# A change to a kernel

A Trainium2 kernel in raw Bass. Each change is traced through the code before it is run; then its result is given, and at the end why.

## The inputs

From the reference program:

~~~python
D_MODEL = 1024
BATCH = 1
SEQ = 256
DEPTH = 2
CTX_LEN = 256
GRID_W = 64
MLA_HEADS = 8
QK_NOPE_DIM = 64
QK_ROPE_DIM = 32
QK_HEAD_DIM = QK_NOPE_DIM + QK_ROPE_DIM
V_HEAD_DIM = 64
Q_LORA_RANK = 256
KV_LORA_RANK = 128
MLA_OUT = MLA_HEADS * V_HEAD_DIM
CONV_DIM = 512
CONV_K = 3
IN_SPLITS = [Q_LORA_RANK,
             Q_LORA_RANK + KV_LORA_RANK,
             Q_LORA_RANK + KV_LORA_RANK + QK_ROPE_DIM,
             Q_LORA_RANK + KV_LORA_RANK + QK_ROPE_DIM + CONV_DIM,
             Q_LORA_RANK + KV_LORA_RANK + QK_ROPE_DIM + 2 * CONV_DIM]
D_IN = Q_LORA_RANK + KV_LORA_RANK + QK_ROPE_DIM + 3 * CONV_DIM
KV_COL_START = Q_LORA_RANK
KV_COL_END = Q_LORA_RANK + KV_LORA_RANK + QK_ROPE_DIM
MIX_WIDTH = MLA_OUT + CONV_DIM
D_FF = 2816
N_MOD = 9
ROPE_BASE = 10000.0
EPS = 1e-6
Q_BLOCK = 128
ATTN_SCALE = 1.0 / math.sqrt(QK_HEAD_DIM)
DEPTH_2 = 1
D_MIX = D_MODEL
ML_HEADS = 4
ML_HEAD_DIM = 128
ML_WIDTH = ML_HEADS * ML_HEAD_DIM
HG_HEADS = 4
CONV_W = 3
def setup_inputs(seed=0):
    out = dict(first_inputs(seed))
    for name, value in second_inputs(seed + 1).items():
        if name != "x":
            out[name + "_2"] = value
    return out
def setup_inputs(seed=0):
    import zlib
    import numpy as np
    out = dict(_drawn_inputs(seed))
    spreads = {}
    factors = {'ctx': 3.245,
     'b_ada': 3.037,
     'q_norm_w': 8.0,
     'kv_norm_w': 8.0,
     'norm1_w_2': 2.976,
     'mlstm_norm_w_2': 14.704,
     'hgrn_lb_logits_2': 8.0,
     'hgrn_norm_w_2': 3.113,
     'norm2_w_2': 6.541}
    for name, (base, spread) in spreads.items():
        noise = np.random.default_rng([zlib.crc32(name.encode()), seed]).standard_normal(out[name].shape)
        drawn = base * np.exp(spread * noise) if base else spread * noise
        out[name] = __import__('jax').numpy.asarray(drawn.astype(out[name].dtype))
    for name, factor in factors.items():
        out[name] = (out[name] * factor).astype(out[name].dtype)
    return out
~~~

## The kernel

This version passes the check below. Parts that the changes do not touch are left out, as marked.

~~~python
from contextlib import ExitStack
import numpy as np
import concourse.bass as bass
from concourse import mybir
F32 = mybir.dt.float32
F32R = mybir.dt.float32r
U32 = mybir.dt.uint32
ACT = mybir.ActivationFunctionType
ALU = mybir.AluOpType
AX_X = mybir.AxisListType.X
P = 128
D = 1024
KC = D // P
CTX, LAT = 256, 256
T = CTX + LAT
FF = 2816
FC = FF // P
DEPTH = 2
N_MOD, N_MOD_2 = 9, 6
HEADS, NOPE, ROPE, VD = 8, 64, 32, 64
QK = NOPE + ROPE
QR, KVR = 256, 128
CONV = 512
GRID = 64
ROWS = LAT // GRID
EPS = 1e-6
SCALE = QK ** -0.5
# ... lines 28 to 31 left out
N_SCALED = 3
MH = 4
MSCALE = P ** -0.5
# ... lines 35 to 50 left out
CONSTS, N_CONSTS = _columns(
# ... lines 52 to 70 left out
def sums_before(n):
    return sum(conditions(column) for column in COLUMNS[:n])
COND_STEP = 9
def _column_steps():
    steps = {}
    for name, first in (("10", 3), ("20", 2), ("11", 2)):
        for p in range(first, UP):
            steps[f"up{name}", p] = 1 if p == 2 else 2
        for n in range(18):
            steps[f"down{name}", n] = 1
    for n in range(4, 9):
        steps["in0", n] = 1
    steps["up11", COND_STEP - 2], steps["up11", COND_STEP - 1], steps["up11", COND_STEP] = 1, 0, 0
    for p in range(3, 9):
        steps["up21", p] = 1
    return steps
COLUMN_STEPS = _column_steps()
def _order():
    order, sides = [], iter(SIDE_UNITS)
    order += [next(sides) for _ in range(FIRST_SIDES)]
# ... lines 91 to 106 left out
def _columns_behind():
    behind, n = {}, 0
    for unit in ORDER:
# ... lines 110 to 112 left out
        behind[AT[unit]] = list(range(n, n + sum(counts)))
        n += sum(counts)
    assert n == len(COLUMNS) and COLUMNS[sum(len(behind[at]) for at in range(AT["up11", COND_STEP]))] == ("mod", 0)
    return behind
COLUMNS_BEHIND = _columns_behind()
HEAD_STEPS = [("rope", 0), ("rope", 1)] + [(what, j) for j in range(HEADS // 2) for what in ("key", "query")]
# ... lines 119 to 125 stand in the diff
    "ml_o": lambda w, hg: 3 * w, "hg_g": lambda w, hg: hg + 4 * w}
def build_program(nc, stream, columns_in, cond_in, x_in, ctx2_in, params_in, consts_in, out, until=None):
    with ExitStack() as stack:
        def sb(name, shape):
            return stack.enter_context(nc.sbuf_tensor(name, shape, F32))
        raw = [sb(f"raw{s}", [P, KC, UNIT]) for s in range(RING)]
# ... lines 132 to 157 left out
        arena = sb("arena", [P, 2 * FC, T])
        bank = [stack.enter_context(nc.psum_tensor(f"bank{b}", [P, 512], F32)) for b in range(8)]
        sems = {}
        def sem(name):
            if name not in sems:
                sems[name] = stack.enter_context(nc.semaphore(name))
            return sems[name]
# ... lines 165 to 167 left out
        def const(name, a=0, n=None, rows=P):
            first, width = CONSTS[name]
            held, first = (consts, first) if first < EARLY_CONSTS else (late, first - EARLY_CONSTS)
            return held[0:rows, first + a:first + a + (width - a if n is None else n)]
        ident, ones = const("ident"), const("ones")
# ... lines 173 to 190 left out
        OUT_BANK = (2, 3, 6, 7, 0, 1, 2, 3)
        PAIR_BANKS = ((0, 1), (2, 3), (6, 7))
        ROW_BANK, TURN_BANK = 4, 5
        TURNED_BANK = (6, 7, 0, 1)
# ... lines 195 to 207 left out
        def adds_before(name):
            return sum(adds(other) for other, _, _ in NORMS[:NORM_AT[name]])
        def sum_bank(name):
            return bank[6 if name == "norm10" else SUM_BANK]
        def raw_parts(name, kc=KC):
            return (1 if START[name] else 2) * kc + sum((1 if START[other] else 2) * KC for other in DELAYED[:DELAYED.index(name)])
# ... lines 214 to 236 left out
        def diags_before(name):
            return sum((T - t0) // P for other, _, t0 in NORMS[:NORM_AT[name]] if other not in DELAYED)
        def before_updates(update):
            return KC * (UPDATES.index(update) if update in UPDATES else 3 * DEPTH + 1 + BANKED.index(update) - 3 * DEPTH)
        IN_BANK = (0, 1, 2, 3) + (6, 7, 2, 3) * 3
        ROPE_BANK = (4, 0)
# ... lines 243 to 245 left out
        class Chain:
            def __init__(self, engine, name):
                self.engine, self.sem, self.n = engine, sem(name), 0
            def mark(self, instruction):
                self.n += 1
                instruction.then_inc(self.sem, 1)
                return self.n
            def wait(self, n):
                self.engine.wait_ge(self.sem, n)
            def link(self, instruction):
                self.wait(self.mark(instruction))
        def attention_units(t0):
            return [(2 * pair + s, tc, CTX if tc * P < CTX else T)
                    for pair in range(HEADS // 2) for tc in range(t0 // P, T // P) for s in range(2)]
        latent = arena[:, 0:4, :]
        conv_in = arena[:, 4:12, :]
        q_heads, k_heads = arena[:, 12:21, :], arena[:, 21:29, :]
# ... lines 263 to 269 stand in the diff
        k_raw = arena[:, 2:6, :]
        q_ml = arena[:, 6:8, :].rearrange("p a (b t) -> p (a b) t", b=2)
        k_ml, v_hg = arena[:, 8:12, :], arena[:, 16:20, :]
        V1 = P + 1
        arena_row = arena.rearrange("p a t -> p (a t)")
        v_ml = arena_row[:, 38 * T:38 * T + 4 * MH * V1].rearrange("p (c h v) -> p c h v", c=4, h=MH)
        o_gate = arena[:, 20:22, :].rearrange("p a (b t) -> p (a b) t", b=2)
        g_gate = arena[:, 22:24, :].rearrange("p a (b t) -> p (a b) t", b=2)
        q_hg = arena[:, 24:26, :].rearrange("p a (b t) -> p (a b) t", b=2)
        k_hg = [arena[:, 26:30, :], arena[:, 30:34, :]]
        decay = [arena[:, 34:38, :], arena[:, 12:16, :]]
        hg_scores = arena[:, 0:4, :].rearrange("p h (c t) -> p h c t", c=2)
        hg_ctx_scores = arena[:, 4:6, :]
        hg_rows = arena[:, 24:26, :].rearrange("p a (b c v) -> p (a b) c v", b=2, c=2)
        hg_out = arena[:, 16:18, :].rearrange("p a (b t) -> p (a b) t", b=2)
# ... lines 285 to 293 left out
        ml_decay = [arena[:, 26 + 2 * e:28 + 2 * e, :].rearrange("p a (b t) -> p (a b) t", b=2) for e in range(2)]
        ml_weight = [arena[:, 30 + 2 * e:32 + 2 * e, :].rearrange("p a (b t) -> p (a b) t", b=2) for e in range(2)]
        ml_rows = arena[:, 12:14, :].rearrange("p a (b c v) -> p (a b) c v", b=2, c=2)
        ml_out = arena[:, 14:16, :].rearrange("p a (b t) -> p (a b) t", b=2)
# ... lines 298 to 302 left out
        gate_tmp = [arena[:, 2 + j, :] for j in range(3)]
# ... lines 304 to 310 left out
        V_HALVES = [n for n, (name, _) in enumerate(HALVES_B) if name.endswith("_v")]
# ... lines 312 to 314 left out
        raw_b = [[arena[:, 2 * e + part, 0:LAT] for part in range(2)] for e in range(3)]
        acc_b = [[arena[:, 6 + 2 * e + part, 0:LAT] for part in range(2)] for e in range(3)]
        product_b = [arena[:, 12 + e, 0:LAT] for e in range(3)]
        def later(n):
            return not (isinstance(n, int) and n == 0)
        def spread(j, rows):
            return const("ident", j, 1, rows=rows).broadcast_to([rows, P])
        def lat_valid(direction, c):
            if direction == 0:
                return c * P, LAT
            return 0, (c + 1) * P
        def taps(rows, cols):
# ... lines 327 to 342 left out
        def _(sp):
# ... lines 344 to 374 left out
        def _(pe):
            class At:
                half, turned, norms, delayed, biased = 0, 0, 0, 0, 0
# ... lines 378 to 449 left out
            def sum_squares(name):
                n, t0 = NORM_AT[name], START[name]
                pe.wait_ge(sem("side_done"), At.turned)
# ... lines 453 to 458 left out
            def spread_scale(name):
                pe.wait_ge(sem("rinv_ready"), DELAYED.index(name) + 1)
                for tc in range((T - START[name]) // P):
                    last = nc.tensor.matmul(sum_bank(name)[:, tc * P:(tc + 1) * P], norm_rinv[:, tc:tc + 1].broadcast_to([P, P]),
                                            ident, start=True, stop=True, skip_group_check=True)
# ... lines 464 to 515 left out
            def norm_sum(name):
                n, t0 = NORM_AT[name], START[name]
                pe.wait_ge(sem("side_done"), At.turned)
# ... lines 519 to 533 left out
            def swiglu(name, norm, norm_after):
                f, t0 = FFNS.index(name), START[norm]
                operand = normed(t0, OPERAND_AREA[norm])
                def pair(p):
# ... lines 538 to 546 left out
                    if p == 0:
                        _, last = joint_product(accs, [operand] * 2, await_chunk)
# ... lines 549 to 586 left out
                        split_product(bank[OUT_BANK[2 * j + sub]][:, 0:T - t0], At.half, normed(t0), KC, 0, sub == 0)\
                            .then_inc(sem("acc_ready"), 1)
                if norm_after not in DELAYED:
                    norm_sum(norm_after)
            def mla_and_conv(i):
                tag, t0 = f"mix{i}", CTX if i == DEPTH - 1 else 0
                def await_chunk(part, kc):
# ... lines 594 to 605 stand in the diff
                    if n == 6:
                        pe.wait_ge(sem(f"latent_moved{tag}"), 4)
                    if n >= 8:
                        pe.wait_ge(sem(f"conv_moved{tag}"), n - 7)
                    start = 0 if n in (2, 3) else t0
                    if n in (0, 2):
                        raw_unit(f"norm2{i}", n // 2, [bank[IN_BANK[m]][:, 0:T - start] for m in (n, n + 1)], start,
# ... lines 613 to 617 left out
                    split_product(bank[IN_BANK[n]][:, 0:T - start], At.half, normed(start), KC, 0, n % 2 == 0)\
# ... lines 619 to 631 left out
                w_q = flat[0][:, 0:2 * HEADS * QK].rearrange("p (k n) -> p k n", k=2)
                w_k, w_v = flat[1][:, 0:HEADS * NOPE], flat[1][:, HEADS * NOPE:HEADS * (NOPE + VD)]
                pe.wait_ge(sem(f"latent_ready{tag}"), 3)
                for n, (what, j) in enumerate(HEAD_STEPS):
                    acc = bank[IN_BANK[8 + n % 4]]
                    if n < 4:
                        pe.wait_ge(sem(f"conv_u{tag}"), n + 1)
                    elif HEAD_STEPS[n - 4][0] == "key":
# ... lines 640 to 645 stand in the diff
                            some = slice(q * (T // parts), (q + 1) * (T // parts))
                            last = nc.tensor.matmul(acc[:, some], latent[:, 2, j * P:(j + 1) * P], w_v[:, some], start=True, stop=True,
                                                    skip_group_check=True)
                            if j == q == 0:
                                last.then_inc(unit_begun, 1)
                    elif what == "key":
                        last = nc.tensor.matmul(acc[:, :], w_k[:, j * P:(j + 1) * P], latent[:, 2, :], start=True, stop=True)
                    else:
                        block_ = j if what == "query" else HEADS // 2 + j
                        for c in range(2):
                            last = nc.tensor.matmul(acc[:, 0:T - t0], w_q[:, c, block_ * P:(block_ + 1) * P], latent[:, c, t0:],
                                                    start=c == 0, stop=c == 1)
                            if n == c == 0:
                                last.then_inc(unit_begun, 1)
# ... lines 660 to 666 stand in the diff
                units = attention_units(t0)
                for n in range(len(units) + 3):
                    if n < len(units):
                        hd, tc, keys = units[n]
                        if n >= 3:
                            pe.wait_ge(sem(f"exp{tag}"), n - 2)
                        nc.tensor.matmul(bank[SCORE_BANKS[n % 3]][:, 0:keys], q_heads[0:QK, hd, tc * P:(tc + 1) * P],
                                         k_heads[0:QK, hd, 0:keys], start=True, stop=True).then_inc(sem(f"score{tag}"), 1)
                    m = n - 2
                    if 0 <= m < len(units):
# ... lines 677 to 680 left out
                        for c in range(keys // P):
                            last = nc.tensor.transpose(bank[6 + m % 2][:, c * P:(c + 1) * P],
                                                       probs[:, m % 3, c * P:(c + 1) * P], ident)
# ... lines 684 to 700 left out
            def projections():
# ... lines 702 to 705 left out
                gate, first = joint_product([bank[6][:, :], bank[0][:, 0:LAT]], [normed(0), normed(CTX)], await_chunk, 2)
                gate.then_inc(sem("gate_sum"), 1)
                first.then_inc(sem("projection_sum"), 1)
                def turn(n):
# ... lines 710 to 713 left out
                    for c in range(4):
                        last = nc.tensor.transpose(bank[4][:, c * P:(c + 1) * P], squares[:, m % 2, c * P:(c + 1) * P], ident)
# ... lines 716 to 780 left out
                        last = nc.tensor.matmul(bank[2][:, at:at + MH], u_rows[d][:, c * P:(c + 1) * P], const("ident", 0, MH, rows=MH),
                                                start=True, stop=True)
                    for b in range(2):
                        at = 2 * 4 * MH + MH * (2 * d + b)
                        last = nc.tensor.matmul(bank[2][:, at:at + MH], floor_rows[d][:, b * P:(b + 1) * P], const("ident", 0, MH, rows=MH),
                                                start=True, stop=True)
# ... lines 787 to 874 left out
        def _(act):
# ... lines 876 to 886 left out
            def side(b):
# ... lines 888 to 890 left out
                nc.scalar.activation(side_row[:, :], bank[ROW_BANK][:, 0:UNIT], ACT.Copy).then_inc(sem("side_row"), 1)
# ... lines 892 to 909 left out
            def delayed_norm(name, first, second, third):
# ... lines 911 to 918 left out
                nc.scalar.activation(norm_rms[:, 0:(T - t0) // P], sum_bank(name)[:, 0:(T - t0) // P], ACT.Sqrt, bias=const("eps"),
                                     scale=1.0 / D).then_inc(sem("rms_ready"), 1)
# ... lines 921 to 926 left out
                nc.scalar.activation(norm_scale[:, t0:], sum_bank(name)[:, 0:T - t0], ACT.Copy).then_inc(sem("scale_moved"), 1)
# ... lines 928 to 932 left out
                for kc in range(KC + 1):
# ... lines 934 to 936 left out
                    if kc == 5:
                        act.wait_ge(sem("bias_sum"), k + 1)
                        nc.scalar.activation(side_row[:, :], bank[BIAS_BANK][:, 0:UNIT], ACT.Copy).then_inc(sem("bias_row"), 1)
                convert(third, 0)
            def modulate(name, kc):
# ... lines 942 to 947 left out
                if kc > 0:
                    act.wait_ge(sem("h_lat_ready"), h_before(name) + kc)
                    own.wait(own.n - (1 if kc < KC and t0 == 0 else 0))
                    nc.scalar.activation(hi(kc - 1)[:, t0:], scaled[:, (kc - 1) % N_SCALED, t0:], ACT.Copy).then_inc(sem("h_high"), 1)
            def norm(name, squared=0, then=None):
# ... lines 953 to 957 left out
                nc.scalar.activation(norm_rms[:, 0:(T - t0) // P], bank[SUM_BANK][:, 0:(T - t0) // P], ACT.Sqrt, bias=const("eps"),
                                     scale=1.0 / D).then_inc(sem("rms_ready"), 1)
# ... lines 960 to 963 left out
                for kc in range(KC + 1):
# ... lines 965 to 968 left out
                    if kc > 0:
                        act.wait_ge(sem("h_lat_ready"), h_before(name) + kc)
                        own.wait(own.n - (1 if kc < KC and t0 == 0 else 0))
                        nc.scalar.activation(areas[OPERAND_AREA[name]][0](kc - 1)[:, t0:], squares[:, (kc - 1) % 4, t0:], ACT.Copy)\
                            .then_inc(sem("h_high"), 1)
            def swiglu(name, norm_name, norm_after):
# ... lines 975 to 978 left out
                def delayed_silu(p=0):
# ... lines 980 to 983 left out
                    own.wait(own.n)
                    last.then_inc(sem("silu_ready"), 1)
                def high(p, j):
                    act.wait_ge(sem("pair_moved"), p + (UP * f + 4))
                    nc.scalar.activation(hidden_parts(name, p)[0][:, t0:], squares[:, j, t0:], ACT.Copy).then_inc(sem("hidden_high"), 1)
# ... lines 989 to 1036 left out
            def mla_and_conv(i):
                tag, t0 = f"mix{i}", CTX if i == DEPTH - 1 else 0
                delayed_norm(f"norm2{i}", *(AT[f"in{i}", j] for j in range(3)))
                for n in range(16):
# ... lines 1041 to 1048 left out
                    if 4 <= c < 12:
                        act.wait_ge(sem(f"conv_sum{tag}"), c - 3)
                        nc.scalar.activation(conv_in[:, c - 4, t0:], bank[IN_BANK[c]][:, 0:T - t0], ACT.Copy)\
                            .then_inc(sem(f"conv_moved{tag}"), 1)
                    if n == 9:
                        for j, width in ((0, QR), (1, KVR)):
                            first = t0 if j == 0 else 0
                            act.wait_ge(sem(f"latent_norm_sum{tag}"), j + 1)
                            nc.scalar.activation(latent_rms[:, j, first:], bank[j][:, 0:T - first], ACT.Sqrt, bias=const("eps"),
                                                 scale=1.0 / width).then_inc(sem(f"latent_rms{tag}"), 1)
                for n, (what, j) in enumerate(HEAD_STEPS):
                    if what == "key":
                        continue
# ... lines 1062 to 1069 stand in the diff
                    elif what == "query":
                        for s in range(2):
                            nc.scalar.activation(q_heads[0:NOPE, 2 * j + s, t0:], acc[NOPE * s:NOPE * (s + 1), 0:T - t0],
                                                 ACT.Copy, scale=SCALE).then_inc(sem(f"query_moved{tag}"), 1)
                    else:
                        nc.scalar.activation(values[:, j, :], acc[:, :], ACT.Copy).then_inc(sem(f"query_moved{tag}"), 1)
                convert(AT[f"out{i}", 0], 0)
# ... lines 1077 to 1080 left out
                for n in range(len(units) + 2):
                    if n in CONV_STEPS[i]:
                        c = CONV_STEPS[i].index(n)
                        act.wait_ge(sem(f"conv_gated{tag}"), c + 1)
                        nc.scalar.activation(h_hi[:, 4 + c, t0:], squares[:, c, t0:], ACT.Copy).then_inc(sem(f"conv_high{tag}"), 1)
# ... lines 1086 to 1094 left out
                    if m >= 0:
# ... lines 1096 to 1099 left out
                        nc.scalar.activation(probs_turned[:, m % 4, 0:keys], bank[6 + m % 2][:, 0:keys], ACT.Copy)\
                            .then_inc(sem(f"prob_turned_moved{tag}"), 1)
                out_product(f"out{i}", f"norm3{i}", AT[f"up2{i}", 0])
            def gate_rows():
                act.wait_ge(sem("gate_abs"), 1)
                own.link(nc.scalar.activation(gate_tmp[0], gate_tmp[0], ACT.Exp, scale=-1.0))
                nc.scalar.activation(gate_tmp[0], gate_tmp[0], ACT.Ln, bias=const("ones", 0, 1)).then_inc(sem("gate_log"), 1)
            def move(n):
                name, c = HALVES_B[n]
                act.wait_ge(sem("projection_sum"), n + 1)
                acc = bank[n % 4]
                if name == "ml_q":
                    last = nc.scalar.activation(q_raw[:, c, :], acc[:, 0:LAT], ACT.Copy)
                elif name == "ml_k":
                    last = nc.scalar.activation(k_raw[:, c, :], acc[:, :], ACT.Copy)
                elif name in ("hg_zf", "hg_zb"):
                    d = int(name == "hg_zb")
                    own.mark(nc.scalar.activation(decay[d][:, c, :], acc[:, :], ACT.Sigmoid))
                    last = nc.scalar.activation(k_hg[d][:, c, :], acc[:, :], ACT.Sigmoid, scale=-1.0)
                elif name == "hg_q":
                    last = nc.scalar.activation(q_hg[:, c, :], acc[:, 0:LAT], ACT.Silu)
                elif name.endswith("_v"):
# ... lines 1122 to 1124 left out
                    last = nc.scalar.activation(squares[:, m % 2, :], acc[:, :], ACT.Copy)
# ... lines 1126 to 1130 left out
            def projections():
                act.wait_ge(sem("bound_logits"), 1)
                for k in range(2):
                    own.link(nc.scalar.activation(bounds[:, k, :, :], small[:, 56:64].rearrange("p (d c) -> p d c", d=2), ACT.Sigmoid,
                                                  scale=-1.0 if k else 1.0))
                nc.scalar.activation(small[:, 33:34], bounds[:, 0, 0, 0:1], ACT.Copy).then_inc(sem("bounds"), 1)
                for n in range(len(HALVES_B) + 2):
# ... lines 1138 to 1141 left out
                    if n - 2 in V_HALVES:
                        m = V_HALVES.index(n - 2)
                        act.wait_ge(sem("value_turned"), m + 1)
                        target, scale = (v_ml[:, :, m, 0:P], 1.0) if m < 4 else (v_hg[:, :, m % 4 * P:(m % 4 + 1) * P], MSCALE)
# ... lines 1146 to 1149 left out
                    if n in DECAY_STEPS:
                        own.wait(own.n)
                        d, pair = divmod(DECAY_STEPS.index(n), 2)
                        for cc in (2 * pair, 2 * pair + 1):
                            nc.scalar.activation(decay[d][:, cc, :], decay[d][:, cc, :], ACT.Identity, bias=bounds[:, 0, d, cc:cc + 1],
                                                 scale=bounds[:, 1, d, cc:cc + 1]).then_inc(sem("decays"), 1)
                    silu = n - (len(HALVES_B) - 2)
                    if 0 <= silu < 3:
                        act.wait_ge(sem("qk_conv"), 8)
                        what = (q_ml, k_ml[:, 0:2, :], k_ml[:, 2:4, :])[silu]
                        nc.scalar.activation(what, what, ACT.Silu).then_inc(sem("conv_silu"), 1)
            def hgrn():
                def blocks(a, size):
                    return a.rearrange("p h (n two b) -> p h n two b", two=2, b=size)
                for level in range(LEVELS + 1):
# ... lines 1165 to 1170 left out
                    for merged, sources, half_of, what in ((q, hg_queries, (1, 0), "query"), (k, hg_keys, (0, 1), "key")):
                        act.wait_ge(sem(f"hg_{what}_updated"), level + 1)
# ... lines 1173 to 1175 left out
                        own.wait(own.n)
                        last.then_inc(sem(f"hg_{what}_merged"), 1)
                for hd in range(MH):
# ... lines 1179 to 1181 left out
                    nc.scalar.activation(hg_ctx_scores[:, hd % 2, :], bank[hd][:, :], ACT.Copy).then_inc(sem("hg_ctx_moved"), 1)
# ... lines 1183 to 1190 left out
                own.wait(own.n)
                nc.scalar.activation(hg_sums, hg_sums, ACT.Sqrt, bias=const("eps"), scale=1.0 / P).then_inc(sem("hg_rms"), 1)
            def mlstm():
                act.wait_ge(sem("u_cols"), 1)
                nc.scalar.activation(small[:, 40:56], small[:, 40:56], ACT.Exp).then_inc(sem("ml_floor"), 1)
                def decays(n):
# ... lines 1197 to 1207 left out
                    own.wait(own.n)
# ... lines 1209 to 1220 left out
                own.wait(own.n)
                nc.scalar.activation(ml_sums, ml_sums, ACT.Sqrt, bias=const("eps"), scale=1.0 / P).then_inc(sem("ml_rms"), 1)
# ... lines 1223 to 1229 left out
            def num_out(n):
                hd, d = n // 2, n % 2
                if d == 0:
# ... lines 1233 to 1237 left out
                    own.wait(own.n)
# ... lines 1239 to 1244 left out
            def high(part, hd):
                act.wait_ge(sem(f"{part}_gated"), hd + 1)
                source, chunk = (hg_out, hd) if part == "hg" else (ml_out, MH + hd)
                nc.scalar.activation(h_hi[:, chunk, CTX:], source[:, hd, :], ACT.Copy).then_inc(sem("out_high"), 1)
            def conv_ffn():
# ... lines 1250 to 1262 left out
                def high(p, j):
                    act.wait_ge(sem("product_b"), p + 4)
                    nc.scalar.activation(hidden_hi[:, p, CTX:], product_b[j], ACT.Copy).then_inc(sem("hidden_high"), 1)
# ... lines 1266 to 1304 left out
        def _(dve):
# ... lines 1306 to 1314 left out
            def side(b):
# ... lines 1316 to 1318 left out
                turned = bank[TURN_BANK][:, 0:64].rearrange("p (q n c) -> p n q c", q=2, c=2)[:, 0:n]
                bias = param("b_ada0", 2 * j, 2 * n).rearrange("p (n q) -> p n q", q=2).unsqueeze(3).broadcast_to([P, n, 2, 2])
                nc.vector.tensor_tensor(mods[0][:, 2 * j:2 * (j + n), :].rearrange("p (n q) c -> p n q c", q=2),
                                        turned, bias, ALU.add).then_inc(sem("side_done"), 1)
# ... lines 1323 to 1368 left out
            def add_square(name, kc):
# ... lines 1370 to 1372 left out
                nc.vector.tensor_tensor(square_sum[:, t0:], square_sum[:, t0:], squares[:, kc % 4, t0:], ALU.add).then_inc(sem("square_added"), 1)
            def delayed_norm(name, first, second, third):
# ... lines 1375 to 1392 left out
                for kc in range(KC + 2):
# ... lines 1394 to 1398 left out
                    if 1 <= kc <= KC:
                        dve.wait_ge(sem("h_scaled"), before + kc)
                        s, b = modulation(name, kc - 1, 0)
                        target = scaled[:, (kc - 1) % N_SCALED, CTX:]
                        nc.vector.tensor_scalar(target, target, s, b, ALU.mult, ALU.add).then_inc(sem("h_lat_ready"), 1)
# ... lines 1404 to 1417 left out
            def norm(name, then=None):
# ... lines 1419 to 1437 left out
                for kc in range(KC + 2):
                    if kc < KC:
                        if split and kc >= 4:
                            dve.wait_ge(sem("h_ready"), before + kc - 3)
                        target = squares[:, kc % 4, t0:] if split else h[:, kc, t0:]
                        nc.vector.tensor_tensor(target, x[:, kc, t0:], factor, ALU.mult).then_inc(sem("h_scaled"), 1)
                    if 1 <= kc <= KC:
                        dve.wait_ge(sem("h_scaled"), before + kc)
                        s, b = modulation(name, kc - 1, 0)
                        target = squares[:, (kc - 1) % 4, CTX:] if split else h[:, kc - 1, CTX:]
# ... lines 1448 to 1456 left out
            def swiglu(name, norm_name):
# ... lines 1458 to 1467 left out
                def delayed_product(p=0):
# ... lines 1469 to 1474 left out
                    own.wait(own.n)
# ... lines 1476 to 1507 left out
            def update_chunk(name, kc, t0):
                dve.wait_ge(sem("acc_ready"), KC * BANKED.index(name) + kc + 1)
                acc = bank[OUT_BANK[kc]]
# ... lines 1511 to 1559 left out
            def mla_and_conv(i):
                tag, t0 = f"mix{i}", CTX if i == DEPTH - 1 else 0
                def delayed_latents(u=0):
                    dve.wait_ge(sem(f"latent_sum{tag}"), 2 * u + 2)
                    for sub in range(2):
                        c, first = 2 * u + sub, t0 if u == 0 else 0
                        target = latent[:, c, :] if c < 3 else q_heads[:, HEADS, :]
                        own.link(nc.vector.tensor_tensor(target[:, first:], bank[c][:, 0:T - first], norm_scale[:, first:], ALU.mult))
                        dve.wait_ge(sem("bias_moved"), DELAYED.index(f"norm2{i}") + 1)
                        for which, a, b in (((1, 0, CTX),) if first == 0 else ()) + ((0, CTX, T),):
                            last = nc.vector.tensor_scalar(target[:, a:b], target[:, a:b], delayed_bias[u][sub][which], None, ALU.add)
                            own.mark(last) if which else None
                        own.wait(own.n)
                        last.then_inc(sem(f"latent_moved{tag}"), 1)
                def latent_norm(j):
                    first = t0 if j == 0 else 0
                    dve.wait_ge(sem(f"latent_rms{tag}"), j + 1)
                    own.link(nc.vector.reciprocal(latent_rinv[:, j, first:], latent_rms[:, j, first:]))
                    for c, w in ((0, param(f"q_norm{i}", 0, 1)), (1, param(f"q_norm{i}", 1, 1))) if j == 0 else \
                            ((2, param(f"kv_norm{i}")),):
# ... lines 1580 to 1602 stand in the diff
                    nc.vector.tensor_tensor(conv_in[:, 4 + c, t0:], conv_in[:, 4 + c, t0:], bank[IN_BANK[12 + c]][:, 0:T - t0], ALU.mult)\
                        .then_inc(sem(f"conv_u{tag}"), 1)
                delayed_norm(f"norm2{i}", *(AT[f"in{i}", j] for j in range(3)))
                for n in range(17):
                    if n in (2, 3):
                        delayed_latents(n - 2)
                    if 3 < n < 15:
                        convert(AT[f"in{i}", (n + 1) // 2], (n + 1) % 2)
                    columns(f"in{i}", n)
                    if n == 9:
                        rope(0)
                    if n in (10, 12):
                        latent_norm((n - 10) // 2)
# ... lines 1616 to 1627 stand in the diff
                for n in range(len(units) + 3):
                    if n < len(units):
                        keys = units[n][2]
                        dve.wait_ge(sem(f"score{tag}"), n + 1)
                        nc.vector.tensor_reduce(small[:, n % 4:n % 4 + 1], bank[SCORE_BANKS[n % 3]][:, 0:keys],
                                                axis=AX_X, op=ALU.max, negate=True).then_inc(sem(f"negmax{tag}"), 1)
                    m = n - 1
                    if 0 <= m < len(units):
                        keys = units[m][2]
                        dve.wait_ge(sem(f"exp{tag}"), m + 1)
                        own.link(nc.vector.reciprocal(small[:, 16 + m % 4:17 + m % 4], small[:, 8 + m % 4:9 + m % 4]))
# ... lines 1639 to 1641 left out
                    if 0 <= m < len(units) and m % 2:
                        hd, tc, _ = units[m]
# ... lines 1644 to 1646 left out
                        own.link(nc.vector.tensor_copy(high, out_))
# ... lines 1648 to 1661 left out
            def gate_rows(part):
                g, log_f, forward, backward = squares[:, 3, :], gate_tmp[0], gate_tmp[1], gate_tmp[2]
                sums = [forward[0:MH, :], backward[0:MH, :]]
                u_back = arena[0:MH, 43, :]
# ... lines 1666 to 1669 left out
                elif part == 1:
                    dve.wait_ge(sem("gate_log"), 1)
                    own.link(nc.vector.scalar_tensor_tensor(log_f, g, 0.0, log_f, ALU.min, ALU.subtract))
                elif part == 2:
                    own.mark(nc.vector.tensor_copy(sums[0], log_f[32:32 + MH, :]))
                    own.mark(nc.vector.tensor_copy(segments(sums[1], False), segments(log_f[96:96 + MH, :], True)))
                    own.link(nc.vector.tensor_copy(segments(u_back, False), segments(g[64:64 + MH, :], True)))
                elif part == 3:
                    for d in range(2):
                        own.link(nc.vector.tensor_tensor_scan(sums[d], sums[d], sums[d], 0.0, ALU.add, ALU.bypass))
                elif part == 4:
                    own.mark(nc.vector.tensor_tensor(u_rows[0], g[0:MH, :], sums[0], ALU.subtract))
                    own.link(nc.vector.tensor_tensor(u_back, u_back, sums[1], ALU.subtract))
# ... lines 1683 to 1689 left out
                else:
# ... lines 1691 to 1694 left out
                    own.wait(own.n)
                    nc.vector.memset(small[:, 39:40], 0.0).then_inc(sem("gate_rows"), 1)
            def qk_conv(group, c):
# ... lines 1698 to 1700 left out
                for source, target, rows, cols in windows:
                    source, target = (a.rearrange("p (r c) -> p r c", c=cols) for a in (source, target))
# ... lines 1703 to 1718 left out
            def first_queries(d, c):
                dve.wait_ge(sem("projected"), 17 + c)
                own.wait(own.n)
                last = nc.vector.tensor_tensor(hg_queries[d][:, c, :], q_hg[:, c, :], decay[d][:, c, CTX:], ALU.mult)
                own.mark(last)
            def diagonal_keys(c):
                nc.vector.tensor_tensor(hg_diagonal[:, c, :], hg_keys[0][:, c, :], hg_keys[1][:, c, :], ALU.add).then_inc(sem("hg_diagonal"), 1)
# ... lines 1726 to 1728 left out
            def projections():
# ... lines 1730 to 1732 left out
                for n in range(len(HALVES_B) - 1):
# ... lines 1734 to 1748 left out
                    elif n == 34:
                        own.wait(own.n)
                        dve.sem_inc(sem("hg_query_updated"), 1)
                        dve.sem_inc(sem("hg_key_updated"), 1)
            def hgrn():
# ... lines 1754 to 1761 left out
                def update(what, level):
                    size = 1 << level
                    shape = [P, MH, LAT // (2 * size), size]
                    dve.wait_ge(sem(f"hg_{what}_merged"), level + 1)
                    own.wait(own.n)
                    for d in range(2):
                        target, half = (hg_queries[d], 1 - d) if what == "query" else (hg_keys[d], d)
# ... lines 1769 to 1772 left out
                    own.wait(own.n)
                    last.then_inc(sem(f"hg_{what}_updated"), 1)
                def join_totals(level):
                    if level:
                        for what in ("query", "key"):
                            dve.wait_ge(sem(f"hg_{what}_updated"), level + 2)
                        t = hg_totals.rearrange("p d (m two b) -> p (d m) two b", two=2, b=1 << (level - 1))[:, :, :, 0]
                        own.mark(nc.vector.tensor_tensor(t[:, :, 0], t[:, :, 0], t[:, :, 1], ALU.mult))
                def place(n):
                    stage = HG_STAGES[n]
                    dve.wait_ge(sem("hg_product"), n + 1)
                    for c in range(2):
                        scores = bank[4 + 2 * (n % 2) + c][:, :].rearrange("p (h t) -> p h t", h=MH)
                        own.wait(own.n) if n == 0 else None
# ... lines 1787 to 1794 left out
                    own.wait(own.n)
# ... lines 1796 to 1806 left out
            def mlstm():
# ... lines 1808 to 1811 left out
                def mask(n):
# ... lines 1813 to 1822 left out
                    own.wait(own.n)
                    last.then_inc(sem("ml_masked"), 1)
                def weigh(n):
# ... lines 1826 to 1838 left out
                    own.wait(own.n)
# ... lines 1840 to 1847 left out
                def num_out(n):
# ... lines 1849 to 1857 left out
                    if d == 1:
# ... lines 1859 to 1865 left out
                        own.wait(own.n)
                        last.then_inc(sem("ml_moved1"), 1)
                def gated(part, hd):
                    if part == "hg":
                        out_, gate, weight, turned = hg_out, g_gate, "hg_norm", bank[6 + hd // 2][:, hd % 2 * LAT:(hd % 2 + 1) * LAT]
                        dve.wait_ge(sem("hg_turned"), hd // 2 * 2 + 2)
                    else:
                        out_, gate, weight, turned = ml_out, o_gate, "ml_norm", bank[TURNED_BANK[hd]][:, 0:LAT]
                        dve.wait_ge(sem("ml_turned"), hd + 1)
                    nc.vector.scalar_tensor_tensor(out_[:, hd, :], turned, param(weight, hd, 1), gate[:, hd, :], ALU.mult, ALU.mult)                        .then_inc(sem(f"{part}_gated"), 1)
# ... lines 1876 to 1904 left out
            def conv_ffn():
                def convolve(p, j):
                    k = 0
                    dve.wait_ge(sem("up_moved"), p + 4)
                    for tap, (ro, co), (ri, ci) in taps(ROWS, GRID):
                        for part in range(2):
                            source = raw_b[j][part].rearrange("p (r c) -> p r c", c=GRID)
                            acc = acc_b[j][part].rearrange("p (r c) -> p r c", c=GRID)
# ... lines 1913 to 1973 left out
        def _(pool):
            own = Chain(pool, "gpsimd_own")
            def add_squares(name):
                n, t0 = NORM_AT[name], START[name]
                pool.wait_ge(sem("norm_summed"), n) if n else None
                for kc in range(1, ADDED):
# ... lines 1980 to 1983 left out
                    nc.gpsimd.tensor_tensor(square_sum[:, t0:], first, squares[:, kc % 4, t0:], ALU.add).then_inc(sem("square_added"), 1)
            add_squares("norm10")
            for i in range(DEPTH):
# ... lines 1987 to 2001 left out
                pool.wait_ge(sem(f"roped{tag}"), 1)
# ... lines 2003 to 2019 left out
    def put(name, value, rows=P):
# ... lines 2021 to 2044 left out
def lay_consts():
    out = np.zeros((P, N_CONSTS), np.float32)
    def put(name, value, first_row=0):
        first, _ = CONSTS[name]
# ... lines 2049 to 2061 left out
    perm = np.zeros((P, P), np.float32)
# ... lines 2063 to 2074 left out
def lay_stream(a):
    out = np.zeros((N_UNITS, P, KC, UNIT), np.float32)
    def rows(w):
# ... lines 2078 to 2147 left out
~~~

## The check

Each version is built for the chip and then run in the instruction-level simulator with its race detector on. The run must end, and the outputs must be finite and agree with the reference within bounds. A version can fail by a data race, a semaphore race, a deadlock, NaN or inf, wrong values, a read of memory that it has not written, or a refusal by the build. The simulator fills memory that was never written with NaN and refuses most reads of bytes that still belong to an earlier tile.

## Change 1, to the kernel above

~~~diff
--- before.py
+++ after.py
@@ -119,7 +119,7 @@
 HEAD_STEPS += [("value", c) for c in range(T // P)]
 ROPE_ROWS = P // ROPE
 def head_moves(steps, ctx_queries):
-    return sum({"rope": 1 + ROPE_ROWS * ctx_queries, "key": 0, "query": 2, "value": 1}[what] for what, _ in HEAD_STEPS[:steps])
+    return sum({"rope": ROPE_ROWS * ctx_queries, "key": 0, "query": 2, "value": 1}[what] for what, _ in HEAD_STEPS[:steps])
 PROJECTIONS = {
     "ml_q": lambda w, hg: 0, "ml_k": lambda w, hg: w, "hg_zf": lambda w, hg: hg + w, "hg_zb": lambda w, hg: hg + 2 * w,
     "hg_q": lambda w, hg: hg, "ml_v": lambda w, hg: 2 * w, "hg_v": lambda w, hg: hg + 3 * w,
@@ -263,7 +263,7 @@
         values = arena[:, 29:33, :]
         probs, probs_turned = arena[:, 33:36, :], arena[:, 36:40, :]
         latent_rms, latent_rinv = arena[:, 38:40, :], arena[:, 40:42, :]
-        rope_raw, rope_tmp = arena[:, 33, :], arena[:, 42, :]
+        rope_parts, rope_tmp = [arena[:, 33, :], arena[:, 34, :]], arena[:, 42, :]
         SCORE_BANKS = (2, 4, 5)
         CONV_STEPS = [[len(attention_units(t)) * (c + 1) // 4 - 1 for c in range(4)] for t in (0, CTX)]
         q_raw = arena[:, 0:2, :].rearrange("p a (b t) -> p (a b) t", b=2)
@@ -594,12 +594,13 @@
                     pe.wait_ge(sem(part), h_before(f"norm2{i}") + kc + 1)
                 def exchange(r):
                     if r == 0:
-                        target, rows, src = bank[ROPE_BANK[0]][0:QK, 0:LAT], QK, q_heads[0:QK, HEADS, CTX:]
+                        last = nc.tensor.matmul(bank[ROPE_BANK[0]][0:QK, 0:LAT], const("perm", 0, QK, rows=QK), q_heads[0:QK, HEADS, CTX:],
+                                                start=True, stop=True)
                     else:
-                        pe.wait_ge(sem(f"query_moved{tag}"), head_moves(2, t0 == 0))
-                        target, rows, src = bank[ROPE_BANK[1]][:, :], P, rope_raw
-                    nc.tensor.matmul(target, const("perm", 0, rows, rows=rows), src, start=True, stop=True)\
-                        .then_inc(sem(f"exchanged{tag}"), 1)
+                        pe.wait_ge(sem(f"roped{tag}"), 3)
+                        nc.tensor.matmul(bank[ROPE_BANK[1]][:, :], ident, rope_parts[0], start=True, stop=False)
+                        last = nc.tensor.matmul(bank[ROPE_BANK[1]][:, :], const("perm"), rope_parts[1], start=False, stop=True)
+                    last.then_inc(sem(f"exchanged{tag}"), 1)
                 for n in range(16):
                     if n % 2 == 0:
                         full_wait(pe, AT[f"in{i}", n // 2])
@@ -640,6 +641,8 @@
                         pe.wait_ge(sem(f"key_moved{tag}"), 2 * HEAD_STEPS[n - 4][1] + 2)
                     else:
                         pe.wait_ge(sem(f"query_moved{tag}"), head_moves(n - 3, t0 == 0))
+                        if HEAD_STEPS[n - 4][0] == "rope":
+                            pe.wait_ge(sem(f"roped{tag}"), 2 + HEAD_STEPS[n - 4][1])
                     if what == "value":
                         parts = 2 if j == 0 else 1
                         for q in range(parts):
@@ -660,7 +663,7 @@
                     last.then_inc(sem(f"head_sum{tag}"), 1)
                     if n == 3:
                         exchange(1)
-                pe.wait_ge(sem(f"roped{tag}"), 1 + HEADS)
+                pe.wait_ge(sem(f"roped{tag}"), 3 + HEADS)
                 pe.wait_ge(sem(f"key_rope{tag}"), 1)
                 pe.wait_ge(sem(f"key_moved{tag}"), HEADS)
                 pe.wait_ge(sem(f"query_moved{tag}"), head_moves(len(HEAD_STEPS), t0 == 0))
@@ -1062,8 +1065,6 @@
                     act.wait_ge(sem(f"head_sum{tag}"), n + 1)
                     acc = bank[IN_BANK[8 + n % 4]]
                     if what == "rope":
-                        nc.scalar.activation(rope_raw[:, j * LAT:(j + 1) * LAT], acc[:, CTX - t0:T - t0], ACT.Copy, scale=SCALE)\
-                            .then_inc(sem(f"query_moved{tag}"), 1)
                         for k in range(ROPE_ROWS if t0 == 0 else 0):
                             nc.scalar.activation(q_heads[NOPE:QK, ROPE_ROWS * j + k, 0:CTX], acc[ROPE * k:ROPE * (k + 1), 0:CTX],
                                                  ACT.Copy, scale=SCALE).then_inc(sem(f"query_moved{tag}"), 1)
@@ -1580,23 +1581,26 @@
                         nc.vector.scalar_tensor_tensor(latent[:, c, first:], latent[:, c, first:], w, latent_rinv[:, j, first:],
                                                        ALU.mult, ALU.mult).then_inc(sem(f"latent_ready{tag}"), 1)
                 def rope(r):
-                    R = slice(NOPE, QK) if r == 0 else slice(0, P)
                     dve.wait_ge(sem(f"exchanged{tag}"), r + 1)
-                    n = 1 + r
-                    f = q_heads[R, HEADS:HEADS + 1, CTX:] if r == 0 else rope_raw.rearrange("p (n t) -> p n t", n=n)
-                    cos = const("cos")[R].unsqueeze(1).broadcast_to([R.stop - R.start, n, LAT])
-                    sin = const("sin")[R].unsqueeze(1).broadcast_to([R.stop - R.start, n, LAT])
-                    turned = rope_tmp[R, 0:n * LAT].rearrange("p (n t) -> p n t", n=n)
-                    own.mark(nc.vector.tensor_tensor(turned, bank[ROPE_BANK[r]][R, 0:n * LAT].rearrange("p (n t) -> p n t", n=n), sin, ALU.mult))
-                    own.link(nc.vector.tensor_tensor(f, f, cos, ALU.mult))
                     if r == 0:
+                        R = slice(NOPE, QK)
+                        f, turned = q_heads[R, HEADS, CTX:], rope_tmp[R, 0:LAT]
+                        own.mark(nc.vector.tensor_tensor(turned, bank[ROPE_BANK[0]][R, 0:LAT], const("sin")[R], ALU.mult))
+                        own.link(nc.vector.tensor_tensor(f, f, const("cos")[R], ALU.mult))
                         nc.vector.tensor_tensor(f, f, turned, ALU.add).then_inc(sem(f"roped{tag}"), 1)
                         dve.wait_ge(sem(f"roped{tag}"), 1)
                         return
                     for hd in range(HEADS):
-                        rows, m = slice(ROPE * (hd % ROPE_ROWS), ROPE * (hd % ROPE_ROWS + 1)), hd // ROPE_ROWS
-                        nc.vector.tensor_tensor(q_heads[NOPE:QK, hd, CTX:], f[rows, m, :], turned[rows, m, :], ALU.add)\
-                            .then_inc(sem(f"roped{tag}"), 1)
+                        m, row = divmod(hd, ROPE_ROWS)
+                        nc.vector.tensor_scalar(q_heads[NOPE:QK, hd, CTX:], bank[ROPE_BANK[1]][ROPE * row:ROPE * (row + 1), m * LAT:(m + 1) * LAT],
+                                                SCALE, None, ALU.mult).then_inc(sem(f"roped{tag}"), 1)
+                def rope_products(j):
+                    acc = bank[IN_BANK[8 + j % 4]][:, CTX - t0:T - t0]
+                    dve.wait_ge(sem(f"head_sum{tag}"), j + 1)
+                    own.mark(nc.vector.tensor_tensor(rope_parts[0][:, j * LAT:(j + 1) * LAT], acc, const("cos"), ALU.mult))
+                    last = nc.vector.tensor_tensor(rope_parts[1][:, j * LAT:(j + 1) * LAT], acc, const("sin"), ALU.mult)
+                    own.wait(own.n)
+                    last.then_inc(sem(f"roped{tag}"), 1)
                 def conv_product(c):
                     dve.wait_ge(sem(f"conv_sum{tag}"), 9 + c)
                     dve.wait_ge(sem(f"conv_moved{tag}"), 5 + c)
@@ -1616,12 +1620,14 @@
                     if n >= 13:
                         conv_product(n - 13)
                 for n, (what, j) in enumerate(HEAD_STEPS):
+                    if what == "rope":
+                        rope_products(j)
                     if what == "key":
                         dve.wait_ge(sem(f"head_sum{tag}"), n + 1)
                         for s in range(2):
                             nc.vector.tensor_copy(k_heads[0:NOPE, 2 * j + s, :], bank[IN_BANK[8 + n % 4]][NOPE * s:NOPE * (s + 1), :])\
                                 .then_inc(sem(f"key_moved{tag}"), 1)
-                        if j == 0:
+                        if j == 1:
                             rope(1)
                 convert(AT[f"out{i}", 0], 0)
                 units = attention_units(t0)
~~~

### Trace

1. The hunks in order.
- `head_moves`: a "rope" step counts `ROPE_ROWS * ctx_queries` on `query_moved`, one less than before.
- `rope_raw` becomes `rope_parts` = arena rows 33 and 34, each [128, 512].
- PE `exchange(1)`: waits `roped >= 3`, then two matmuls in one group into `bank[ROPE_BANK[1]]` = bank 0.
- PE head loop: at n = 4, 5 a new wait `roped >= 2 + j`.
- PE final wait: `roped >= 3 + HEADS` = 11.
- ScalarE: the copy into `rope_raw` and its `query_moved` increment go.
- VectorE: `rope(1)` becomes a scaled copy out of bank 0; new `rope_products(j)` reads `bank[IN_BANK[8 + j % 4]]` and increments `roped`.
- VectorE head loop: `rope_products(j)` at the rope steps; `rope(1)` moves from key 0 to key 1.

2. Indices. HEAD_STEPS: n = 0, 1 rope; n = 2 key 0, 3 query 0, 4 key 1, 5 query 1, 6 to 9 keys and queries 2, 3; 10 to 13 values. `IN_BANK = (0, 1, 2, 3) + (6, 7, 2, 3) * 3`, so IN_BANK[8..11] = 6, 7, 2, 3. Rope step 0 lands in bank 6, rope step 1 in bank 7. ROPE_ROWS = 128 / 32 = 4. Layer i = 0 has t0 = 0, layer i = 1 has t0 = 256.

3. Counts on `query_moved`. For t0 = 0 ScalarE increments 4 per rope step, 2 per query, 1 per value: 8 + 8 + 4 = 20, equal to `head_moves(14, True)`. At n = 4 PE waits `head_moves(1, True)` = 4, at n = 5 it waits 8, at n = 7 `head_moves(4, True)` = 10. For t0 = 256 the rope steps give 0; the waits at n = 4 and 5 are for 0, the total is 12. All increments come from ScalarE. The counts agree.

4. Counts on `roped`, all from VectorE in queue order: `rope(0)` gives 1, `rope_products(0)` 2, `rope_products(1)` 3, `rope(1)` 4 to 11. The GpSimd wait `roped >= 1` still means `rope(0)`. The final wait of 11 covers all eight heads. Does the reuse of banks 6 and 7 by PE come after the VectorE reads? At n = 4 PE waits 2, at n = 5 it waits 3. In `rope_products` the cos product is marked, `own.wait(own.n)` is issued after the sin product, and the increment rides on the sin product; the Trainium skill (PSUM page) states that the VectorE queue is strict FIFO. The sin product, which carries the increment, follows the cos product on that queue, and both read the same `acc`. This closes the write-after-read against PE.

5. Deadlock? VectorE: `rope_products(0)` needs `head_sum >= 1`, `rope_products(1)` needs 2, key 0 needs 3, key 1 needs 5, then `rope(1)` needs `exchanged >= 2`. PE: after n = 3, `exchange(1)` needs `roped >= 3`, which needs only `head_sum >= 2`, given at n = 1. n = 4 needs `roped >= 2` and `query_moved >= 4`. Key 1 gets `head_sum >= 5` from n = 4, after `exchange(1)`. n = 6 needs `key_moved >= 2`, n = 8 needs 4, which comes before `rope(1)`. No cycle forms.

6. Readers of bank 6 at n = 0, layer 0 (t0 = 0). ScalarE:
`act.wait_ge(sem(f"head_sum{tag}"), n + 1)`, then for k = 0..3 `nc.scalar.activation(q_heads[NOPE:QK, ROPE_ROWS * j + k, 0:CTX], acc[ROPE * k:ROPE * (k + 1), 0:CTX], ...)`.
That reads bank 6, partitions 0-31, 32-63, 64-95, 96-127, columns 0 to 255: all four quadrants.
VectorE: `dve.wait_ge(sem(f"head_sum{tag}"), j + 1)`, then two `tensor_tensor` reads of `bank[6][:, 256:512]`, all 128 partitions.
Both engines are released by the same value, `head_sum >= 1`.

7. Does anything order the two readers? Before the change ScalarE alone read the rope banks, and VectorE touched only bank 0 after `exchanged`. Now `rope_products` waits on `head_sum` only; it has no wait on `query_moved`. The ScalarE rope branch waits on `head_sum` only; it has no wait on `roped`. Earlier waits cannot stand in: `query_moved` and `roped >= 2` are produced by these very instructions, and everything earlier on either queue precedes them. The columns are disjoint (0:256 against 256:512), but the Trainium skill (PSUM page) says two engines on one bank and quadrant collide, a ScalarE read against a VectorE read included, whether or not the columns are the same. So the accesses to bank 6 are unordered and conflict. The same holds at n = 1: bank 7, both released by `head_sum >= 2`. For layer 1, `range(ROPE_ROWS if t0 == 0 else 0)` is empty and VectorE reads alone, so the fault belongs to layer 0, which runs first.

8. New SBUF bytes. `rope_parts[0]` and `[1]` are written in columns 0:256 by j = 0 and 256:512 by j = 1, all partitions, before PE reads them under `roped >= 3`; both are fully written. Rows 33 and 34 are `probs[:, 0]` and `probs[:, 1]`; scores start after PE's wait of 11, which follows `exchanged >= 2`, so the matmul reads are over by then. The previous users of rows 33 and 34 include `probs` and the feed-forward's arena areas; the lines that order those are left out. The writer of row 33 changes from ScalarE to VectorE, gated by the same `head_sum`.

9. Operands. Each `tensor_tensor` in `rope_products` has one PSUM input [128, 256] and one SBUF constant; `const("cos")` was broadcast as [rows, LAT] before, so its width is 256. The `tensor_scalar` reads 32 partitions of PSUM from 0, 32, 64 or 96 and writes partitions 64:96, in fp32. The matmul group has `start=True` on the first and `start=False` on the second, 512 columns, one bank. Bank 0 was already the target of `exchange(1)`, and VectorE is its only reader here.

10. Values. Before: `f*cos + (perm.T @ f)*sin`. After: `f*cos + perm.T @ (f*sin)`, scaled afterwards. These agree only if the sin table has the same value on the two partitions that `perm` exchanges, that is, if the sign of the rotation sits in `perm` and not in the table. The lines of `lay_consts` that fill `perm` and `sin` are left out, so this stays open. `SCALE` is applied once, in the `tensor_scalar`, and head `hd` takes rows `32*row` and column half `m` as before.

11. Weighing. Semaphore counts match and no cycle exists. The fault the printed lines show is step 7: ScalarE and VectorE read banks 6 and 7 in the same quadrants with no semaphore between them, in layer 0. The lack of order holds on every schedule, and it is met at the first head step, long before any output is compared. A sign error from step 10 is only possible and would come later, as wrong values. The forecast is a PSUM bank conflict reported as a data race; the remaining chance is that disjoint read-against-read columns go unreported.

Verdict before the run: it fails with a data race (chance of passing: 14 in 100).

### Result

The version failed with a data race.

~~~text
PsumBankConflict: PSUM bank conflict (core 0): Activation READ(bank6) and the earlier DVE READ(bank6) both use PSUM bank 6, partitions 0-31, and nothing orders them: the earlier instruction is DVE instruction #519 and engine Activation is only synchronized with DVE instructions through #514.
Prior Instruction I-17008 : DVE TensorTensor out=[dt.float32@arena_set+17408:[[22528, 128], [1, 256]]] in=[dt.float32@bank6_set+256:[[512, 128], [1, 256]], dt.float32@consts_set+672:[[929, 128], [1, 256]]] op=AluOpType.mult  update:S[ropedmix0]++1
Current Instruction I-13497 : ACT Activation wait:S[head_summix0]>=1 out=[dt.float32@arena_set+1447936:[[22528, 32], [1, 256]]] in=[dt.float32@bank6_set:[[512, 32], [1, 256]], 0, 0.10206207261596575, 0] func=ActivationFunctionType.Copy  update:S[query_movedmix0]++1
~~~

## Trying a fix

Step 7 already found this. The Activation READ of bank 6 and DVE #519, the sin product that increments `ropedmix0`, are both released by `head_summix0` alone; Activation knows DVE only through #514. A repair must order the readers, for bank 7 too. VectorE waiting on `query_moved` reuses counts ScalarE already gives.

~~~diff
--- before.py
+++ after.py
@@ -1598,4 +1598,6 @@
                     acc = bank[IN_BANK[8 + j % 4]][:, CTX - t0:T - t0]
                     dve.wait_ge(sem(f"head_sum{tag}"), j + 1)
+                    if t0 == 0:
+                        dve.wait_ge(sem(f"query_moved{tag}"), head_moves(j + 1, True))
                     own.mark(nc.vector.tensor_tensor(rope_parts[0][:, j * LAT:(j + 1) * LAT], acc, const("cos"), ALU.mult))
                     last = nc.vector.tensor_tensor(rope_parts[1][:, j * LAT:(j + 1) * LAT], acc, const("sin"), ALU.mult)
~~~

In layer 0 VectorE now waits for 4, then 8, so all four ScalarE copies of bank 6, then of bank 7, precede its products. Those copies need only `head_sum`, so no cycle forms; later ScalarE increments follow the counted ones. Layer 1 keeps its single reader and needs no wait. The remaining risk is step 10: if the rotation sign sits in the sin table rather than in `perm`, wrong values would now show. Chance of passing: 72 in 100.

The patched version passed the check.

The run confirms that the wait cures the conflict on bank 6 and that the counts 4 and 8 build and end; the patched version was not run on a chip. It keeps the whole change and only orders VectorE's reads of each rope bank after ScalarE's in layer 0. The wait for bank 7 was not tested alone. A wait for `roped` in the ScalarE rope branch would order the pair the other way round.

## Why change 1 failed

The rule comes from the Trainium skill (PSUM — Partial Sum Buffer): two engines that use one bank and quadrant at the same time collide, read against read and at disjoint columns too. Before the change ScalarE was the only printed reader of the banks at the rope steps, so `head_sum` was enough. A chip would be harmed when the reads overlap: the same page reports status 1004 and wrong data for colliding readers; no chip run is shown.

The trace in hindsight. Steps 6 and 7 decided it. One sentence of step 7 is false as written: before the change VectorE did not touch only bank 0. It also read bank 4 in `rope(0)`, banks 6, 7, 2 and 3 in `conv_product`, and banks 2 and 6 in the key copies. What holds is that ScalarE alone read the results of the two rope steps on the printed lines, so the conclusion of the step stands. The totals 20, 12 and 11 recount correctly. Step 10 left the sign of `sin` against `perm` open on left-out lines; the patched version keeps the same matmuls and products and passed, so the values agree within the check's bounds. Step 8 rested on left-out lines for the earlier users of rows 33 and 34; the patched version raises no race there in the simulator. The conflict on bank 7 from step 7 is not in the message; the patch's wait for 8 at j = 1 orders that bank too.

To carry over. When a change lets a second engine among TensorE, ScalarE and VectorE read or write a PSUM bank and quadrant that another of them also uses, check that semaphore waits, direct or through a chain, order the two accesses, reads against reads included. A shared wait on the producer's semaphore and disjoint columns do not order them.
